# A change to a kernel

A Trainium2 kernel in Tile for eight cores. Each change is traced through the code before it is run; then its result is given, and at the end why.

## The inputs

From the reference program:

~~~python
D_MODEL = 2048
BATCH = 1
SEQ = 256
DEPTH = 1
D_MIX = D_MODEL
A_WIDTH = D_MIX // 2
A_HEADS = 8
A_HEAD_DIM = A_WIDTH // A_HEADS
IDX_HEADS = 16
IDX_DIM = 64
TOPK_MAX = 256
Q_BLOCK = 64
B_WIDTH = D_MIX - A_WIDTH
B_HEADS = 4
B_KEY_WIDTH = B_WIDTH // 2
B_DK = B_KEY_WIDTH // B_HEADS
B_DV = B_WIDTH // B_HEADS
GATE_RANK = 16
GATE_TEMP = 16.0
CHUNK = 64
NUM_BUCKETS = 32
MAX_DISTANCE = 128
EPS = 1e-6
IN_WIDTHS = (A_WIDTH, A_WIDTH, A_WIDTH, A_WIDTH,
             IDX_HEADS * IDX_DIM, IDX_DIM, IDX_HEADS,
             B_KEY_WIDTH, B_KEY_WIDTH, B_WIDTH, B_WIDTH,
             GATE_RANK)
IN_COLS = sum(IN_WIDTHS)
kernel_name = "hymba_dsa_gla_adaln_trunk"
_drawn_inputs = setup_float32
def setup_float32(seed: int = 0) -> dict:
    key = jax.random.key(0)
    ks = jax.random.split(key, 12)
    f32 = jnp.float32
    nrm = lambda k, shape, s: jax.random.normal(k, shape, f32) * s
    return {
        "x": nrm(ks[0], (BATCH, SEQ, D_MODEL), 1.0),
        "c": nrm(ks[1], (BATCH, D_MODEL), 1.0),
        "w_ada": nrm(ks[2], (DEPTH, D_MODEL, 3 * D_MODEL), 0.5 * D_MODEL ** -0.5),
        "b_ada": nrm(ks[3], (DEPTH, 3 * D_MODEL), 0.02),
        "norm_g": 1.0 + nrm(ks[4], (DEPTH, D_MODEL), 0.02),
        "w_in": nrm(ks[5], (DEPTH, D_MODEL, IN_COLS), D_MODEL ** -0.5),
        "w_alpha_up": nrm(ks[6], (DEPTH, GATE_RANK, B_KEY_WIDTH), GATE_RANK ** -0.5),
        "b_alpha": nrm(ks[7], (DEPTH, B_KEY_WIDTH), 0.02),
        "gla_g": 1.0 + nrm(ks[8], (DEPTH, B_DV), 0.02),
        "w_out": nrm(ks[9], (DEPTH, D_MIX, D_MODEL), D_MIX ** -0.5),
        "rel_bias": nrm(ks[10], (NUM_BUCKETS, A_HEADS), 0.5),
        "final_g": 1.0 + nrm(ks[11], (D_MODEL,), 0.02),
    }
def setup_float32(seed=0):
    import zlib
    import numpy as np
    out = dict(_drawn_inputs(seed))
    spreads = {}
    factors = {'b_ada': 3.811,
     'norm_g': 7.565,
     'b_alpha': 30.617,
     'gla_g': 33.376,
     'rel_bias': 3.618,
     'final_g': 8.644}
    for name, (base, spread) in spreads.items():
        noise = np.random.default_rng([zlib.crc32(name.encode()), seed]).standard_normal(out[name].shape)
        drawn = base * np.exp(spread * noise) if base else spread * noise
        out[name] = __import__('jax').numpy.asarray(drawn.astype(out[name].dtype))
    for name, factor in factors.items():
        out[name] = (out[name] * factor).astype(out[name].dtype)
    return out
def setup_inputs():
    return {k: jnp.asarray(v).astype(jnp.bfloat16) for k, v in setup_float32(0).items()}
~~~

## The kernel

This version passes the check below. Parts that the changes do not touch are left out, as marked.

~~~python
import math
import numpy as np
from concourse import bass, mybir
from concourse import libnrt as L
BF = mybir.dt.bfloat16
F32 = mybir.dt.float32
SYNC = mybir.DependencyInfo(mybir.DependencyClass.Sync, mybir.DependencyReason.DATA)
ACT = mybir.ActivationFunctionType
OP = mybir.AluOpType
AX = mybir.AxisListType
GROUPS = [list(range(8))]
EIGHT = ("core_a", "core_b", "hbm")
NEG = -(2.0 ** 100)
TAKEN = -(2.0 ** 127)
# ... lines 15 to 20 stand in the diff
        "w_out": (None, None, EIGHT),
        "rel_bias": (None, EIGHT),
        "final_g": (EIGHT,),
    }
def bucket_bounds():
    d = np.arange(256)
    df = np.maximum(d, 1).astype(np.float32)
    large = 16 + (np.log(df / np.float32(16)) / np.float32(math.log(8.0)) * np.float32(16)).astype(np.int32)
    large = np.minimum(large, 31)
    return np.where(d < 16, d, large)
def onehot_table():
    b = bucket_bounds()
    t = np.zeros((33, 384), np.float32)
    for j in range(383):
        d = 255 - j
        if d >= 0:
            t[b[d], j] = 1.0
        else:
            t[32, j] = 1.0
    return t
def selection_table():
    t = np.zeros((128, 32), np.float32)
    for p in range(128):
        t[p, p % 32] = 1.0
    return t
def head_table():
    t = np.zeros((16, 16), np.float32)
    for c in range(4):
        for e in range(2):
            for g in range(2):
                t[4 * (2 * g + c // 2) + 2 * (c % 2) + e, 4 * c + 2 * g + e] = 1.0
    return t
def causal_table():
    t = np.where(np.arange(256)[None, :] <= np.arange(256)[:, None], 0.0, NEG).astype(np.float32)
    return t.reshape(2, 8, 16, 256).transpose(1, 0, 2, 3).reshape(256, 256).astype(mybir.dt.np(BF))
def decay_table():
    tri = np.zeros((128, 128), np.float32)
    for c in (0, 64):
        tri[c:c + 64, c:c + 64] = -np.triu(np.ones((64, 64)))
    mid, last = tri[:, [31, 95]], tri[:, [63, 127]]
    return np.concatenate([tri - np.repeat(mid, 64, axis=1), last - mid, last, mid], axis=1)
def packed_table():
    t = np.zeros((8, 128, 183), np.float32)
    t[:, :, 0:32] = selection_table()
    t[:, :, 32:166] = decay_table()
    t[:, 0:16, 166:182] = head_table()
    t[0::2, :, 182] = 128.0 ** -0.5
    t[1::2, :, 182] = 1.0
    return t.reshape(1024, 183)
def peer(arm, r):
    phys = L.logical_to_physical_core_id(arm.logical - arm.logical % 8 + r, arm.node_id_4)
    pa = L.PhysicalAddress.from_phys(phys, node_id=arm.node_id_4)
    return dict(pid=pa.pnc, routing_id=pa.rid, dma_engine_mask=L.get_dma_mask_from_physical(arm.pa.phys, phys))
def arrivals(arm, r):
    phys = L.logical_to_physical_core_id(arm.logical - arm.logical % 8 + r, arm.node_id_4)
    return L.get_dma_mask_from_physical(phys, arm.pa.phys).bit_count()
def kernel(tc, ins, outs):
    nc = tc.nc
    with (
        tc.sbuf_pool(name="sb", bufs=1) as sb,
        tc.tile_pool(name="ps", bufs=8, space=bass.MemoryType.PSUM) as ps,
        tc.tile_pool(name="dr", bufs=1, space=bass.MemoryType.DRAM) as dr,
    ):
# ... lines 84 to 90 stand in the diff
    pair = pid // 2
    PE, DVE, ACTE, POOL, SP = (nc.tensor, nc.vector, nc.scalar, nc.gpsimd, nc.sync)
    onehot_d = nc.inline_tensor(onehot_table().astype(mybir.dt.np(BF)), name="onehot_tab")
    pack_d = nc.inline_tensor(packed_table(), name="pack_tab")
    causal_d = nc.inline_tensor(causal_table(), name="causal_tab")
    def bank(name):
        return ps.tile([128, 512], F32, name=name, tag="b")
    def bank16(name):
        return ps.tile([128, 1024], BF, name=name, tag="b")
# ... lines 100 to 112 stand in the diff
    vv = tile("vv", [128, 2, 2, 128], BF)
    gg = tile("gg", [128, 2, 256])
    msk = tile("msk", [32, 256], BF)
    mall = tile("mall", [128, 2, 256], BF)
    ssrow = tile("ssrow", [1, 256])
    ssall = tile("ssall", [2, 256])
    mixb = tile("mixb", [128, 256], BF)
    mixball = tile("mixball", [128, 8, 256], BF)
    mixa = tile("mixa", [128, 2, 128], BF)
# ... lines 122 to 134 stand in the diff
            for r in range(8):
                sent[r] += LINC
            return cc.remote_dma_broadcast_einops(dst, src, remote_sem=sem, local_sem=LOC, **pat)
        def exchange(sem, bufs, sends):
            for arm in tc.SwitchCoreId([E.Pool], n=128):
                me = arm.logical % 8
                n = 0
                for r, dst, src in sends(me):
                    to = peer(arm, r)
                    cc.remote_dma(dst, src, remote_sem=sem, local_sem=LOC, **to)
                    n += to["dma_engine_mask"].bit_count()
                if arm.logical < 8:
                    sent[me] += n
                total = sum(arrivals(arm, s) for s in range(8) for r, _, _ in sends(s) if r == me)
                if total:
                    cc.wait_inc(sem, total, acquire=bufs)
        flow = []
        def paced(inst, depth=3):
# ... lines 153 to 176 stand in the diff
        DVE.memset(ones32[:], 1.0)
        meanw = tile("meanw", [2, 128])
        DVE.memset(meanw[:], 1.0 / 256.0)
        eps = tile("eps", [128, 1])
# ... lines 181 to 322 stand in the diff
        def by_rank(a):
            return a.rearrange("p (t r q) -> p r t q", t=2, r=8)
        ACTE.copy(out=zst[:, :, 0], in_=by_rank(pz[0][:, 0:256]))
        gates["z"] = DVE.tensor_copy(out=zst[:, :, 1], in_=by_rank(pz[1][:, 0:256]))
        ACTE.copy(out=zbst[:, 0], in_=pz[0][:, 0:256])
        DVE.tensor_copy(out=zbst[:, 1], in_=pz[1][:, 0:256])
        def zq_sends(me):
            p, i = me // 2, me % 2
            return [(r, zq[:, p, :], zst[:, r].rearrange("p a b c -> p (a b c)")) for r in range(8)] if i == 0 else []
        def zb_sends(me):
            p, i = me // 2, me % 2
            return [(2 * (2 * (p % 2) + j) + e, zrx[:, p // 2], zbst[:, j])
# ... lines 335 to 364 stand in the diff
        for c in range(4):
            PE.matmul(piw[32 * c:32 * (c + 1), 0:4], lhsT=iwq[:].rearrange("h t q -> h (t q)"), rhs=hsel[:, 4 * c:4 * (c + 1)],
                      start=True, stop=True)
        iwp = tile("iwp", [128, 4])
        DVE.tensor_copy(out=iwp[:], in_=piw[:, 0:4])
        rl = tile("rl", [128, 4, 256])
        acc = tile("acc", [128, 256])
        psc = [bank(f"psc{i}") for i in range(4)]
        for g in range(2):
            for e in range(2):
                PE.matmul(psc[2 * g + e][:, 0:256], lhsT=zq[64 * e:64 * (e + 1), 2 * g:2 * g + 2, :].rearrange("p a b -> p (a b)"),
                          rhs=ikT[64 * e:64 * (e + 1), :], start=True, stop=True)
        DVE.tensor_scalar(acc[:], psc[0][:, 0:256], 0.0, iwp[:, 0:1], OP.max, OP.mult)
        for i in range(1, 4):
            ACTE.activation(rl[:, i, :], psc[i][:, 0:256], ACT.Relu)
            DVE.scalar_tensor_tensor(out=acc[:], in0=rl[:, i, :], scalar=iwp[:, i:i + 1], in1=acc[:], op0=OP.mult, op1=OP.add)
        v_proj(range(2, 4))
        ppre = bank("ppre")
        for t in range(2):
            s = slice(128 * t, 128 * (t + 1))
            PE.matmul(ppre[:, s], lhsT=baT[:, s], rhs=walpha[:], start=(t == 0), stop=False)
            PE.matmul(ppre[:, s], lhsT=ones[0:1, :], rhs=barow[:], start=False, stop=(t == 1))
        v_proj(range(4, 7))
        psel = bank("psel")
        PE.matmul(psel[0:32, 0:256], lhsT=sel, rhs=acc[:], start=True, stop=True)
        la = tile("la", [128, 256])
        lr = tile("lr", [128, 256])
        lm = tile("lm", [128, 256])
        ACTE.activation(la[:], ppre[:, 0:256], ACT.Abs)
        ACTE.activation(la[:], la[:], ACT.Exp, scale=-1.0)
        ACTE.activation(lr[:], ppre[:, 0:256], ACT.Relu, scale=-1.0)
        ACTE.activation(la[:], la[:], ACT.Ln, bias=1.0)
# ... lines 397 to 403 stand in the diff
        work = tile("work", [32, 256])
        top = tile("top", [32, 8, 8])
        DVE.tensor_tensor(work[:], psel[0:32, 0:256], causal[:], OP.add)
        for i in range(8):
            DVE.max(out=top[:, i, :], in_=work[:])
            DVE.match_replace(out=work[:], in_to_replace=top[:, i, :], in_values=work[:], imm_value=TAKEN)
        gates["m"] = DVE.tensor_scalar(msk[:], work[:], TAKEN, NEG, OP.not_equal, OP.mult)
        wo_v = ins["w_out"][0].rearrange("(k p) c -> p k c", p=128)
        for k in (8, 12, 0, 4):
            held = SP.dma_start(out=wo[:, k:k + 4, :], in_=wo_v[:, k:k + 4, :])
            if k == 8:
                after(held, "m")
            paced(held)
        v_proj(range(7, 13))
        pbc = bank("pbc")
        for t in range(2):
            PE.matmul(pbc[:, 134 * t:134 * (t + 1)], lhsT=lm[:, 128 * t:128 * (t + 1)], rhs=ntri, start=True, stop=True)
        v_proj(range(13, 16))
        bc = tile("bc", [128, 2, 134])
        ACTE.copy(out=bc[:], in_=pbc[:, 0:268].rearrange("p (a b) -> p a b", a=2))
        ACTE.copy(out=vst[:], in_=pv[:].rearrange("p (j t) -> p j t", j=2))
        def v_sends(me):
            p, i = me // 2, me % 2
            return [(2 * p + j, vv[:, i, t, :], vst[:, t, 128 * j:128 * (j + 1)]) for j in range(2) for t in range(2)]
        exchange(S_V, [vv[:]], v_sends)
        dd = tile("dd", [128, 2, 128])
        wlm = tile("wlm", [128, 3, 2, 2])
        POOL.tensor_scalar(dd[:], bc[:, :, 0:128], CLAMP, -CLAMP, OP.min, OP.max)
        ACTE.activation(wlm[:].rearrange("p w t c -> p t w c"), bc[:, :, 128:134].rearrange("p t (w c) -> p t w c", w=3), ACT.Exp, scale=1.0 / 16)
        wl = wlm[:].rearrange("p w t c -> p w (t c)")
        ddf = dd[:].rearrange("p a b -> p (a b)")
        eq = tile("eq", [128, 256])
        ek = tile("ek", [128, 256])
        ACTE.activation(ek[:], ddf, ACT.Exp, scale=-1.0 / 16)
        ACTE.activation(eq[:], ddf, ACT.Exp, scale=1.0 / 16, bias=qbias[:, 0:1])
        qt = tile("qt", [128, 256], BF)
        kt = tile("kt", [128, 256], BF)
        POOL.tensor_tensor(kt[:], ek[:], zrx[:, 1], OP.mult)
        POOL.tensor_tensor(qt[:], eq[:], zrx[:, 0], OP.mult)
        px = [bank("px0"), bank("px1")]
        columns(lambda j: (px[j][:, 0:256], True, True), wx, (0, 1), range(16))
        for j in range(2):
            ACTE.activation(xst[:, j, :], px[j][:, 0:256], ACT.Copy, scale=xscale)
        def x_sends(me):
            p, i = me // 2, me % 2
            return [(2 * p + j, qk[:, i, :], xst[:, j, :]) for j in range(2)]
        exchange(S_X, [qk[:]], x_sends)
        pkt = bank16("pkt")
        for t in range(2):
            PE.transpose(pkt[:, 128 * t:128 * (t + 1)], kt[:, 128 * t:128 * (t + 1)], ident[:])
        pat = bank("pat")
        for t in range(2):
            s = slice(128 * t, 128 * (t + 1))
            PE.matmul(pat[:, s], lhsT=kt[:, s], rhs=qt[:, s], start=True, stop=True)
        ktT = tile("ktT", [128, 2, 128], BF)
        atf = tile("atf", [128, 2, 128], BF)
        ACTE.copy(out=ktT[:], in_=pkt[:, 0:256].rearrange("p (a b) -> p a b", a=2))
        ACTE.copy(out=atf[:], in_=pat[:, 0:256].rearrange("p (a b) -> p a b", a=2))
        atm = tile("atm", [128, 2, 128], BF)
        for t in range(2):
            POOL.affine_select(out=atm[:, t, :], in_=atf[:, t, :], pattern=[[1, 128]], compare_op=OP.is_ge, fill=0.0,
                               base=0, channel_multiplier=-1)
        POOL.memset(atm[0:64, :, 64:128], 0.0)
        inc = sum(bcast(mall[:, t, :], msk[16 * t:16 * (t + 1), :], S_M, repeat="R q s -> S (R q) s") for t in range(2))
        cc.wait_inc(S_M, inc, acquire=[mall[:]])
        py = [bank("py0"), bank("py1")]
        sge = tile("sge", [128, 2, 256])
        def silu(j):
            ACTE.activation(sge[:, j, :], py[j][:, 0:256], ACT.Exp, scale=-1.0)
            ACTE.activation(sge[:, j, :], sge[:, j, :], ACT.Ln, bias=1.0)
            ACTE.activation(sge[:, j, :], sge[:, j, :], ACT.Exp, scale=-1.0)
            DVE.tensor_tensor(gg[:, j, :], py[j][:, 0:256], sge[:, j, :], OP.mult)
        y_of = lambda j: (py[j][:, 0:256], True, True)
        columns(y_of, wy, (1,), range(0, 4))
        pu = [bank("pu0"), bank("pu1")]
        uw = tile("uw", [128, 3, 128])
        for j in range(3):
            lo = 64 * (j % 2)
            o = 64 * (j - j % 2)
            PE.matmul(pu[j % 2][:, o:o + 128], lhsT=ktT[lo:lo + 64, j // 2, :], rhs=vv[lo:lo + 64, 1, j // 2, :],
                      start=True, stop=True)
            ACTE.activation(uw[:, j, :], pu[j % 2][:, o:o + 128], ACT.Copy, scale=wl[:, 0, j:j + 1])
        stm = tile("stm", [128, 3, 128], BF)
        for j in range(1, 3):
            DVE.scalar_tensor_tensor(out=uw[:, j, :], in0=uw[:, j - 1, :], scalar=wl[:, 1, j:j + 1],
                                     in1=uw[:, j, :], op0=OP.mult, op1=OP.add)
        DVE.tensor_tensor(stm[:], uw[:], wl[:, 2, 1:4].unsqueeze(2).to_broadcast([128, 3, 128]), OP.mult)
        columns(y_of, wy, (1,), range(4, 16))
        silu(1)
        columns(y_of, wy, (0,), range(0, 4))
        po = bank("po")
        for t in range(2):
            s = slice(128 * t, 128 * (t + 1))
            PE.matmul(po[:, s], lhsT=vv[:, 1, t, :], rhs=atm[:, t, :], start=(t == 0), stop=False)
        for j in (1, 2, 3):
            s = slice(64 * j, 64 * (j + 1))
            PE.matmul(po[:, s], lhsT=stm[:, j - 1, :], rhs=qt[:, s], start=False, stop=(j == 3))
# ... lines 501 to 503 left out
        ACTE.copy(out=gcf[:], in_=glag[:])
        ACTE.activation(osq[:], po[:, 0:256], ACT.Square)
        columns(y_of, wy, (0,), range(4, 8))
        pss = bank("pss")
        PE.matmul(pss[0:1, 0:256], lhsT=ones[:, 0:1], rhs=osq[:], start=True, stop=True)
        ACTE.copy(out=ssrow[:], in_=pss[0:1, 0:256])
        ACTE.activation(osb[:], po[:, 0:256], ACT.Copy, scale=gcf[:, 0:1])
        def s_sends(me):
            p, i = me // 2, me % 2
            return [(2 * p + j, ssall[i:i + 1, :], ssrow[:]) for j in range(2)]
        exchange(S_SS, [ssall[:]], s_sends)
        nmx = tile("nmx", [128, 2])
        sm = tile("sm", [128, 2])
        pr = tile("pr", [128, 384], BF)
        dg = tile("dg", [128, 2, 128], BF)
        pT = tile("pT", [128, 384], BF)
        lsl = [slice(0, 128), slice(128, 384)]
        plg = [bank("plg0"), bank("plg1")]
        for t in range(2):
            n = 128 * (t + 1)
            PE.matmul(plg[t][:, 0:n], lhsT=ident[:], rhs=tb[:, 256 - n:256], start=True, stop=False)
            PE.matmul(plg[t][:, 0:n], lhsT=qk[:, 0, 128 * t:128 * (t + 1)], rhs=qk[:, 1, 0:n], start=False, stop=False)
            PE.matmul(plg[t][:, 0:n], lhsT=ident[:], rhs=mall[:, t, 0:n], start=False, stop=True)
        for t in range(2):
            n = 128 * (t + 1)
            DVE.tensor_reduce(nmx[:, t:t + 1], plg[t][:, 0:n], AX.X, OP.max, negate=True)
            ACTE.activation(pr[:, lsl[t]], plg[t][:, 0:n], ACT.Exp, bias=nmx[:, t:t + 1], accum_out=sm[:, t:t + 1])
        columns(y_of, wy, (0,), range(8, 16))
        silu(0)
        pgt = bank("pgt")
        for k in range(16):
            for h in range(2):
                PE.matmul(pgt[:, h:h + 1], lhsT=wg[:, k, 128 * h:128 * (h + 1)], rhs=cT[:, k:k + 1],
                          start=(k == 0 and h == 0), stop=False)
        for h in range(2):
            PE.matmul(pgt[:, h:h + 1], lhsT=brow[0:1, 2, 128 * h:128 * (h + 1)], rhs=ones[0:1, 0:1],
                      start=False, stop=(h == 1))
        pms = bank("pms")
        PE.matmul(pms[:, 0:256], lhsT=meanw[:], rhs=ssall[:], start=True, stop=True)
        rr = tile("rr", [128, 256])
        ACTE.activation(rr[:], pms[:, 0:256], ACT.Ln, bias=eps[:, 0:1])
        ACTE.activation(rr[:], rr[:], ACT.Exp, scale=-0.5)
        og = tile("og", [128, 256])
        DVE.tensor_tensor(og[:], osb[:], gg[:, 1, :], OP.mult)
        gtc = tile("gtc", [128, 2])
        gdg = tile("gdg", [128, 2, 128], BF)
        ACTE.copy(out=gtc[:], in_=pgt[:, 0:2])
        for t in range(2):
            DVE.reciprocal(sm[:, t:t + 1], sm[:, t:t + 1])
            DVE.tensor_scalar(dg[:, t, :], ident[:], sm[:, t:t + 1], None, OP.mult)
        for h in range(2):
            DVE.tensor_scalar(gdg[:, h, :], ident[:], gtc[:, h:h + 1], None, OP.mult)
        DVE.tensor_tensor(mixb[:], og[:], rr[:], OP.mult)
        cc.wait_inc(S_MB, bcast(mixball[:], mixb[:], S_MB, repeat="R p f -> S p R f"), acquire=[mixball[:]])
        ppt = [bank("ppt0"), bank("ppt1")]
        poa = [bank("poa0"), bank("poa1")]
        for t in range(2):
            n = 128 * (t + 1)
            for b in range(t + 1):
                PE.matmul(ppt[t][:, 128 * b:128 * (b + 1)], lhsT=pr[:, 128 * (t + b):128 * (t + b + 1)], rhs=dg[:, t, :],
                          start=(b == 0), stop=(b == t))
            ACTE.copy(out=pT[:, lsl[t]], in_=ppt[t][:, 0:n])
        pg = bank("pg")
        PE.matmul(pg[:, 0:256], lhsT=ones[:], rhs=gdg[:].rearrange("p a b -> p (a b)"), start=True, stop=False)
        PE.matmul(pg[:, 256:512], lhsT=ones[0:1, :], rhs=fgrow[:], start=False, stop=True)
        gbc = tile("gbc", [128, 256], BF)
        fgb = tile("fgb", [128, 256])
        wog = tile("wog", [128, 16, 256], BF)
        ACTE.copy(out=gbc[:], in_=pg[:, 0:256])
        ACTE.copy(out=fgb[:], in_=pg[:, 256:512])
        def gate(k):
            DVE.tensor_tensor(wog[:, k:k + 4, :], wo[:, k:k + 4, :], gbc[:].unsqueeze(1).to_broadcast([128, 4, 256]), OP.mult)
        for t in range(2):
            for b in range(t + 1):
                PE.matmul(poa[t][:, 0:128], lhsT=vv[:, 0, b, :], rhs=pT[:, 128 * (t + b):128 * (t + b + 1)],
                          start=(b == 0), stop=(b == t))
            DVE.tensor_tensor(mixa[:, t, :], poa[t][:, 0:128], gg[:, 0, 128 * t:128 * (t + 1)], OP.mult)
            sem = (S_MA0, S_MA1)[t]
            cc.wait_inc(sem, bcast(mixaall[t][:], mixa[:, t, :], sem, repeat="R p f -> S p R f"), acquire=[mixaall[t][:]])
        for k in (8, 12, 0, 4):
# ... lines 584 to 590 stand in the diff
        wo_b(0)
        wo_b(1)
        zsq = tile("zsq", [128, 256], BF)
        fs = tile("fs", [128, 2])
        res = tile("res", [128, 2, 2048], BF)
        out_v = out[0].rearrange("(t p) d -> p t d", p=128)
        for t in range(2):
            for r in range(8):
                PE.matmul(pyo[t][:, 0:256], lhsT=mixaall[t][:, r, :], rhs=wog[:, r, :], start=False, stop=(r == 7))
            ACTE.activation(zsq[:], pyo[t][:, 0:256], ACT.Square, accum_out=zssall[t][:, 0:1])
            def q_sends(me):
                return [(0, zssall[t][:, me:me + 1], zssall[t][:, 0:1])] if me else []
            def o_sends(me):
                return [(0, zall[t][:, me], zall[t][:, 0])] if me else []
            exchange((S_Q0, S_Q1)[t], [zssall[t][:]], q_sends)
            DVE.tensor_tensor(zall[t][:, 0, :], pyo[t][:, 0:256], fgb[:], OP.mult)
            exchange((S_O0, S_O1)[t], [zall[t][:]], o_sends)
        for t in range(2):
            DVE.tensor_reduce(fs[:, t:t + 1], zssall[t][:], AX.X, OP.add)
            ACTE.activation(fs[:, t:t + 1], fs[:, t:t + 1], ACT.Ln, scale=1.0 / 2048, bias=eps[:, 0:1])
            ACTE.activation(fs[:, t:t + 1], fs[:, t:t + 1], ACT.Exp, scale=-0.5)
            r_v = res[:, t, :].rearrange("p (r c) -> p r c", r=8)
            DVE.tensor_scalar(r_v[:, 0:6], zall[t][:, 0:6], fs[:, t:t + 1], None, OP.mult)
            ACTE.activation(r_v[:, 6:8], zall[t][:, 6:8], ACT.Copy, scale=fs[:, t:t + 1])
            SP.dma_start(out=out_v[:, t, :], in_=res[:, t, :])
        for arm in tc.SwitchCoreId([E.Pool], n=128):
            cc.wait_inc(LOC, sent[arm.logical % 8], block_collective=True)
~~~

## The check

Each version is built for the chip and then run in the instruction-level simulator with its race detector on. The run must end, and the outputs must be finite and agree with the reference within bounds. A version can fail by a data race, a semaphore race, a deadlock, NaN or inf, wrong values, a read of memory that it has not written, or a refusal by the build. The simulator fills memory that was never written with NaN and refuses most reads of bytes that still belong to an earlier tile. Tile gives a tile its slot at its first write; tiles of one tag take their slots in the order in which the code first writes them, while other ready work may be reordered; a deadlock over slots is found when the kernel is built.

## Change 1, to the kernel above

~~~diff
--- before.py
+++ after.py
@@ -15,6 +15,8 @@
 CLAMP = 16.0 * 80.0
 def input_shard_spec():
     return {
+        "x": (None, None, EIGHT),
+        "norm_g": (None, EIGHT),
         "w_alpha_up": (None, None, ("core_a", "core_b")),
         "b_alpha": (None, ("core_a", "core_b")),
         "gla_g": (None, "hbm"),
@@ -84,7 +86,6 @@
         body(tc, nc, ins, outs[0], sb, ps, dr)
 def body(tc, nc, ins, out, sb, ps, dr):
     pid = nc.sync.partition_id()
-    pid_pe = nc.tensor.partition_id()
     pid_act = nc.scalar.partition_id()
     pid_ve = nc.vector.partition_id()
     par = pid % 2
@@ -100,13 +101,16 @@
     def tile(name, shape, dt=F32):
         return sb.tile(shape, dt, name=name)
     modc = tile("modc", [128, 4])
-    modall = tile("modall", [128, 8, 4])
+    hown = tile("hown", [128, 2, 256], BF)
+    hT = [tile(f"hT{b}", [128, 8, 256], BF) for b in range(2)]
+    ssx = tile("ssx", [128, 2])
+    ssxall = tile("ssxall", [128, 8, 2])
     zst = tile("zst", [128, 8, 2, 2, 16])
     zq = tile("zq", [128, 4, 64])
     zbst = tile("zbst", [128, 2, 256])
     zrx = tile("zrx", [128, 2, 256])
-    wsl = tile("wsl", [128, 2, 112], BF)
-    ws = tile("ws", [128, 8, 224], BF)
+    wsl = tile("wsl", [128, 2, 96], BF)
+    ws = tile("ws", [128, 8, 192], BF)
     xst = tile("xst", [128, 2, 256])
     qk = tile("qk", [128, 2, 256])
     vst = tile("vst", [128, 2, 256], BF)
@@ -122,13 +126,13 @@
     mixaall = [tile(f"mixaall{t}", [128, 8, 128], BF) for t in range(2)]
     zall = [tile(f"zall{t}", [128, 8, 256], BF) for t in range(2)]
     zssall = [tile(f"zssall{t}", [128, 8]) for t in range(2)]
-    shared = [t[:] for t in (modall, ws, zq, zrx, qk, vv, mall, ssall, mixball, *mixaall, *zall, *zssall)]
+    shared = [t[:] for t in (ssxall, *hT, ws, zq, zrx, qk, vv, mall, ssall, mixball, *mixaall, *zall, *zssall)]
     E = mybir.EngineType
     with (
         tc.manual_schedule(engines={E.PE, E.DVE, E.Activation, E.Pool, E.SP}),
-        tc.collective(replica_groups=GROUPS, shared_outs=shared, sems=16) as cc,
+        tc.collective(replica_groups=GROUPS, shared_outs=shared, sems=18) as cc,
     ):
-        (S_WS, S_MOD, S_Z, S_ZB, S_X, S_V, S_M, S_SS, S_MB, S_MA0, S_MA1, S_O0, S_O1, S_Q0, S_Q1, LOC) = cc.sems
+        (S_XS, S_H0, S_H1, S_WS, S_Z, S_ZB, S_X, S_V, S_M, S_SS, S_MB, S_MA0, S_MA1, S_O0, S_O1, S_Q0, S_Q1, LOC) = cc.sems
         sent = {r: 0 for r in range(8)}
         LINC = POOL.remote_dma_broadcast_local_sem_inc
         def bcast(dst, src, sem, **pat):
@@ -153,24 +157,29 @@
             if len(flow) >= depth:
                 tc.add_manual_dep(inst.ins, flow[-depth], SYNC, reason="bounded number of loads in flight")
             flow.append(inst.ins.name)
-        x_sb = tile("x_sb", [128, 2, 2048], BF)
-        x_v = ins["x"][0].rearrange("(t p) d -> p t d", p=128)
-        ACTE.dma_start(out=x_sb[:, 0, :], in_=x_v[:, 0, :])
-        ACTE.dma_start(out=x_sb[:, 1, :], in_=x_v[:, 1, :])
+        x_sb = tile("x_sb", [128, 2, 256], BF)
+        crow = tile("crow", [16, 128], BF)
         brow = tile("brow", [1, 3, 256], BF)
         gcol = tile("gcol", [128, 2], BF)
         onehot = tile("onehot", [33, 384], BF)
         relb = tile("relb", [32, 1], BF)
+        ACTE.dma_start(out=crow[:], in_=ins["c"][0].rearrange("(k p) -> k p", p=128))
+        ACTE.dma_start(out=x_sb[:], in_=ins["x"][0].rearrange("(t p) d -> p t d", p=128))
         ACTE.preload_act_table_set("natural_log_exp_and_others")
-        crow = tile("crow", [16, 128], BF)
-        SP.dma_start(out=crow[:], in_=ins["c"][0].rearrange("(k p) -> k p", p=128))
         w_ada = ins["w_ada"][0].rearrange("(k p) c -> p k c", p=128)
         w_in = ins["w_in"][0].rearrange("(k p) c -> p k c", p=128)
+        w_in_b = ins["w_in"][0].rearrange("(r b p) c -> p b r c", b=2, p=128)
         wss = tile("wss", [128, 16, 2, 256], BF)
         for kk in range(0, 16, 4):
             for j in range(2):
                 paced(SP.dma_start(out=wss[:, kk:kk + 4, j, :],
                                    in_=w_ada[:, kk:kk + 4, bass.ds(pid * 256 + 2048 * j, 256)]), 5)
+            if kk == 0:
+                SP.dma_start(out=brow[:], in_=ins["b_ada"].rearrange("o (j c) -> o j c", j=3)[:, :, bass.ds(pid * 256, 256)])
+            if kk == 4:
+                SP.dma_start(out=gcol[:], in_=ins["norm_g"][0].rearrange("(k p) -> p k", p=128))
+        SP.dma_start(out=wsl[:, :, 0:80], in_=w_in[:, bass.ds(pid * 2, 2), 5120:5200])
+        SP.dma_start(out=wsl[:, :, 80:96], in_=w_in[:, bass.ds(pid * 2, 2), 8272:8288])
         ones = tile("ones", [128, 128], BF)
         DVE.memset(ones[:], 1.0)
         ones32 = tile("ones32", [128, 128])
@@ -181,142 +190,114 @@
         DVE.memset(eps[:], 1e-6)
         qbias = tile("qbias", [128, 1])
         DVE.memset(qbias[:], -0.5 * math.log(128.0))
-        DVE.memset(wsl[:, :, 80:96], 0.0)
         ident = tile("ident", [128, 128], BF)
         POOL.affine_select(out=ident[:], in_=ones[:], pattern=[[-1, 128]], compare_op=OP.is_equal, fill=0.0,
                            base=0, channel_multiplier=1)
         relw = tile("relw", [33, 128], BF)
         POOL.memset(relw[:], NEG)
+        walpha = tile("walpha", [32, 128], BF)
+        POOL.memset(walpha[:], 0.0)
+        ident32 = tile("ident32", [128, 128])
+        DVE.tensor_copy(out=ident32[:], in_=ident[:])
+        sq = tile("sq", [128, 2, 256], BF)
+        for t in range(2):
+            ACTE.activation(sq[:, t, :], x_sb[:, t, :], ACT.Square, accum_out=ssx[:, t:t + 1])
+        cc.wait_inc(S_XS, bcast(ssxall[:], ssx[:], S_XS, repeat="R p f -> S p R f"), acquire=[ssxall[:]])
         for t in range(2):
             POOL.memset(zssall[t][:], 0.0)
             POOL.memset(zall[t][:], 0.0)
-        ident32 = tile("ident32", [128, 128])
-        DVE.tensor_copy(out=ident32[:], in_=ident[:])
         wz, wx, wv, wy, wg, wo = (tile(n, [128, 16, 256], BF) for n in ("wz", "wx", "wv", "wy", "wg", "wo"))
-        def load(dst, src, off, ks=(0, 4, 8, 12)):
+        def load(dst, off, ks=(0, 4, 8, 12)):
             for k in ks:
-                paced(SP.dma_start(out=dst[:, k:k + 4, :], in_=src[:, k:k + 4, bass.ds(off, 256)]))
+                paced(SP.dma_start(out=dst[:, k:k + 4, :], in_=w_in_b[:, k // 8, k % 8:k % 8 + 4, bass.ds(off, 256)]))
         wz_off = pair * 256 + par * 1104 + 4096
-        SP.dma_start(out=wsl[:, :, 0:80], in_=w_in[:, bass.ds(pid * 2, 2), 5120:5200])
-        SP.dma_start(out=wsl[:, :, 96:112], in_=w_in[:, bass.ds(pid * 2, 2), 8272:8288])
-        load(wz, w_in, wz_off, (0, 4))
+        load(wz, wz_off, (0, 4))
         csig = tile("csig", [16, 128])
         ACTE.activation(csig[:], crow[:], ACT.Exp, scale=-1.0)
-        ACTE.dma_start(out=brow[:], in_=ins["b_ada"].rearrange("o (j c) -> o j c", j=3)[:, :, bass.ds(pid_act * 256, 256)])
-        ACTE.dma_start(out=gcol[:], in_=ins["norm_g"][0].rearrange("(k p) -> p k", p=128)[:, bass.ds(pid_act * 2, 2)])
-        ACTE.dma_start(out=relb[:], in_=ins["rel_bias"][:, :])
         DVE.tensor_scalar(csig[:], csig[:], 1.0, None, OP.add)
         DVE.reciprocal(csig[:], csig[:])
         cact_r = tile("cact_r", [16, 128], BF)
         DVE.tensor_tensor(cact_r[:], csig[:], crow[:], OP.mult)
-        sq = tile("sq", [128, 2048], BF)
-        ssx = tile("ssx", [128, 2])
+        pxt = bank16("pxt")
+        for t in range(2):
+            for b in range(2):
+                PE.transpose(pxt[:, 256 * b + 128 * t:256 * b + 128 * (t + 1)], x_sb[:, t, 128 * b:128 * (b + 1)], ident[:])
+        pcg = bank16("pcg")
+        PE.transpose(pcg[:, 0:16], cact_r[:], ident[0:16, 0:16])
+        cT = tile("cT", [128, 16], BF)
+        DVE.tensor_copy(out=cT[:], in_=pcg[:, 0:16])
         rsx = tile("rsx", [128, 2])
         rdg = tile("rdg", [128, 2, 128])
-        rbc = tile("rbc", [128, 2, 128])
-        uT = tile("uT", [128, 16, 256])
-        cT = tile("cT", [128, 16], BF)
-        pts = {}
-        prb = [None, None]
-        def transposes(t):
-            for h in range(2):
-                pt = pts[t, h] = bank16(f"pxt{t}{h}")
-                for k in range(8):
-                    kk = 8 * h + k
-                    PE.transpose(pt[:, 128 * k:128 * (k + 1)], x_sb[:, t, 128 * kk:128 * (kk + 1)], ident[:])
-        def rstd(t):
-            ACTE.activation(sq[:], x_sb[:, t, :], ACT.Square, accum_out=ssx[:, t:t + 1])
-            ACTE.activation(rsx[:, t:t + 1], ssx[:, t:t + 1], ACT.Ln, scale=1.0 / 2048, bias=eps[:, 0:1])
-            ACTE.activation(rsx[:, t:t + 1], rsx[:, t:t + 1], ACT.Exp, scale=-0.5)
-        def spread(t):
+        rbc = tile("rbc", [128, 256])
+        uT = tile("uT", [128, 2, 256])
+        DVE.tensor_reduce(rsx[:], ssxall[:].rearrange("p r t -> p t r"), AX.X, OP.add)
+        ACTE.activation(rsx[:], rsx[:], ACT.Ln, scale=1.0 / 2048, bias=eps[:, 0:1])
+        ACTE.activation(rsx[:], rsx[:], ACT.Exp, scale=-0.5)
+        for t in range(2):
             DVE.tensor_scalar(rdg[:, t, :], ident32[:], rsx[:, t:t + 1], None, OP.mult)
-            prb[t] = bank(f"prb{t}")
-            PE.matmul(prb[t][:, 0:128], lhsT=ones32[:], rhs=rdg[:, t, :], start=True, stop=True)
-        def spread_copy(t):
-            DVE.tensor_copy(out=rbc[:, t, :], in_=prb[t][:, 0:128])
-        def scaled(t, h):
-            DVE.tensor_tensor(uT[:, 8 * h:8 * h + 8, 128 * t:128 * (t + 1)],
-                              pts[t, h][:].rearrange("p (k c) -> p k c", k=8),
-                              rbc[:, t, :].unsqueeze(1).to_broadcast([128, 8, 128]), OP.mult)
-        transposes(0)
-        rstd(0)
-        rstd(1)
+        prb = bank("prb")
+        PE.matmul(prb[:, 0:256], lhsT=ones32[:], rhs=rdg[:].rearrange("p a b -> p (a b)"), start=True, stop=True)
+        DVE.tensor_copy(out=rbc[:], in_=prb[:, 0:256])
+        DVE.tensor_tensor(uT[:], pxt[:, 0:512].rearrange("p (b c) -> p b c", b=2),
+                          rbc[:].unsqueeze(1).to_broadcast([128, 2, 256]), OP.mult)
+        POOL.tensor_copy(out=relw[0:32, :], in_=relb[:].to_broadcast([32, 128]))
+        ACTE.dma_start(out=relb[:], in_=ins["rel_bias"][:, :])
         pack = tile("pack", [128, 183])
         causal = tile("causal", [32, 256], BF)
         barow = tile("barow", [1, 128], BF)
         glag = tile("glag", [128, 1], BF)
-        walpha = tile("walpha", [16, 128], BF)
         fgrow = tile("fgrow", [1, 256], BF)
         ACTE.dma_start(out=onehot[:], in_=onehot_d[:, :])
         ACTE.dma_start(out=pack[:], in_=pack_d[bass.ds(pid_act * 128, 128), :])
         ACTE.dma_start(out=causal[:], in_=causal_d[bass.ds(pid_act * 32, 32), :])
         ACTE.dma_start(out=barow[:], in_=ins["b_alpha"][:, :])
         ACTE.dma_start(out=glag[:], in_=ins["gla_g"].rearrange("o p -> p o"))
-        ACTE.dma_start(out=walpha[:], in_=ins["w_alpha_up"][0])
+        ACTE.dma_start(out=walpha[16:32, :], in_=ins["w_alpha_up"][0])
         ACTE.dma_start(out=fgrow[:], in_=ins["final_g"].rearrange("(o p) -> o p", o=1))
         sel, ntri, hsel, xscale = pack[:, 0:32], pack[:, 32:166], pack[0:16, 166:182], pack[:, 182:183]
-        pcg = bank16("pcg")
-        PE.transpose(pcg[:, 0:16], cact_r[:], ident[0:16, 0:16])
-        DVE.tensor_copy(out=cT[:], in_=pcg[:, 0:16])
-        spread(0)
-        transposes(1)
-        spread_copy(0)
-        scaled(0, 0)
-        spread(1)
-        scaled(0, 1)
-        spread_copy(1)
-        scaled(1, 0)
-        scaled(1, 1)
-        POOL.tensor_copy(out=relw[0:32, :], in_=relb[:].to_broadcast([32, 128]))
         pmod = bank("pmod")
-        warm = bank("warm")
         for k in range(16):
             for j in range(2):
                 for h in range(2):
                     c = 2 * j + h
                     PE.matmul(pmod[:, c:c + 1], lhsT=wss[:, k, j, 128 * h:128 * (h + 1)], rhs=cT[:, k:k + 1],
                               start=(k == 0 and c == 0), stop=(k == 15 and c == 3))
-            if k == 0:
+            if k == 3:
                 for j in range(2):
                     for h in range(2):
                         PE.matmul(pmod[:, 2 * j + h:2 * j + h + 1], lhsT=brow[0:1, j, 128 * h:128 * (h + 1)],
                                   rhs=ones[0:1, 0:1], start=False, stop=False)
-            if k in (11, 15):
-                for w in range(2):
-                    PE.matmul(warm[:], lhsT=wss[:, k, 0, 0:128], rhs=wss[:, k - w].rearrange("p a b -> p (a b)"),
-                              start=True, stop=True)
         DVE.scalar_tensor_tensor(out=modc[:, 0:2], in0=pmod[:, 2:4], scalar=1.0, in1=gcol[:], op0=OP.add, op1=OP.mult)
         made = DVE.tensor_copy(out=modc[:, 2:4], in_=pmod[:, 0:2])
-        cc.wait_inc(S_MOD, bcast(modall[:], modc[:], S_MOD, repeat="R p f -> S p R f"), acquire=[modall[:]])
+        gates = {"h": made}
+        def after(inst, gate):
+            tc.add_manual_dep(inst.ins, gates[gate].ins.name, SYNC, reason="leave the queues to the exchange")
+        DVE.tensor_scalar(hown[:, 0, :], uT[:, 0, :], modc[:, 0:1], modc[:, 2:3], OP.mult, OP.add)
+        ACTE.activation(hown[:, 1, :], uT[:, 1, :], ACT.Identity, bias=modc[:, 3:4], scale=modc[:, 1:2])
+        for b in range(2):
+            sem = (S_H0, S_H1)[b]
+            cc.wait_inc(sem, bcast(hT[b][:], hown[:, b, :], sem, repeat="R p f -> S p R f"), acquire=[hT[b][:]])
+        cc.wait_inc(S_WS, bcast(ws[:], wsl[:].rearrange("p a c -> p (a c)"), S_WS, repeat="R p f -> S p R f"), acquire=[ws[:]])
+        warm = bank("warm")
+        for w in range(6):
+            PE.matmul(warm[:], lhsT=wss[:, w, 0, 0:128], rhs=wss[:, w].rearrange("p a b -> p (a b)"), start=True, stop=True)
         pb = bank("pb")
         PE.matmul(pb[:, 0:384], lhsT=relw[:], rhs=onehot[:], start=True, stop=True)
         brep = tile("brep", [128, 384], BF)
-        gates = {"mod": made}
-        def after(inst, gate):
-            tc.add_manual_dep(inst.ins, gates[gate].ins.name, SYNC, reason="leave the queues to the exchange")
-        held = SP.dma_start(out=wz[:, 8:12, :], in_=w_in[:, 8:12, bass.ds(wz_off, 256)])
-        after(held, "mod")
+        bd = dr.tile([128, 384], BF, name="bd")
+        wv_off = pair * 256 + par * 4176 + 2048
+        held = SP.dma_start(out=wz[:, 8:12, :], in_=w_in_b[:, 1, 0:4, bass.ds(wz_off, 256)])
+        after(held, "h")
         paced(held)
-        load(wz, w_in, wz_off, (12,))
-        wv_off = pair * 256 + par * 4176 + 2048
-        load(wv, w_in, wv_off)
-        bd = dr.tile([128, 384], BF, name="bd")
-        hT = tile("hT", [128, 16, 256], BF)
-        for k in range(16):
-            a1 = modall[:, k // 2, k % 2:k % 2 + 1]
-            b1 = modall[:, k // 2, 2 + k % 2:3 + k % 2]
-            if k in (1, 6, 10, 13):
-                POOL.tensor_scalar(hT[:, k, :], uT[:, k, :], a1, b1, OP.mult, OP.add)
-            elif k in (2, 5, 8, 12, 15):
-                ACTE.activation(hT[:, k, :], uT[:, k, :], ACT.Identity, bias=b1, scale=a1)
-            else:
-                DVE.tensor_scalar(hT[:, k, :], uT[:, k, :], a1, b1, OP.mult, OP.add)
-        cc.wait_inc(S_WS, bcast(ws[:], wsl[:].rearrange("p a c -> p (a c)"), S_WS, repeat="R p f -> S p R f"), acquire=[ws[:]])
+        load(wz, wz_off, (12,))
+        load(wv, wv_off, (0, 4))
+        def h(k):
+            return hT[k // 8][:, k % 8, :]
         def columns(ps_of, w, js, ks):
             for k in ks:
                 for j in js:
                     p, first, last = ps_of(j)
-                    PE.matmul(p, lhsT=w[:, k, 128 * j:128 * (j + 1)], rhs=hT[:, k, :],
+                    PE.matmul(p, lhsT=w[:, k, 128 * j:128 * (j + 1)], rhs=h(k),
                               start=(k == 0 and first), stop=(k == 15 and last))
         pz = [bank("pz0"), bank("pz1")]
         columns(lambda j: (pz[j][:, 0:256], True, True), wz, (0, 1), range(16))
@@ -335,30 +316,31 @@
                     for j in range(2) for e in range(2)] if i == 1 else []
         exchange(S_Z, [zq[:]], zq_sends)
         exchange(S_ZB, [zrx[:]], zb_sends)
-        wx_off = pair * 256 + par * 1024
-        held = SP.dma_start(out=wx[:, 0:4, :], in_=w_in[:, 0:4, bass.ds(wx_off, 256)])
+        held = SP.dma_start(out=wv[:, 8:12, :], in_=w_in_b[:, 1, 0:4, bass.ds(wv_off, 256)])
         after(held, "z")
         paced(held)
-        load(wx, w_in, wx_off, (4, 8, 12))
+        load(wv, wv_off, (12,))
+        load(wx, pair * 256 + par * 1024)
         for off, j in ((7248, 1), (3072, 0)):
             for k in (0, 8):
-                paced(SP.dma_start(out=wy[:, k:k + 8, 128 * j:128 * (j + 1)], in_=w_in[:, k:k + 8, bass.ds(pid * 128 + off, 128)]))
+                paced(SP.dma_start(out=wy[:, k:k + 8, 128 * j:128 * (j + 1)],
+                                   in_=w_in_b[:, k // 8, :, bass.ds(pid * 128 + off, 128)]))
         psm = bank("psm")
         for k in range(16):
-            PE.matmul(psm[0:112, 0:256], lhsT=ws[:, k // 2, 112 * (k % 2):112 * (k % 2 + 1)], rhs=hT[:, k, :],
+            PE.matmul(psm[0:96, 0:256], lhsT=ws[:, k % 8, 96 * (k // 8):96 * (k // 8 + 1)], rhs=h(k),
                       start=(k == 0), stop=(k == 15))
         ikT = tile("ikT", [128, 256])
         iwq = tile("iwq", [16, 2, 16])
-        baT = tile("baT", [16, 256], BF)
+        baT = tile("baT", [32, 256], BF)
         DVE.tensor_copy(out=iwq[:].unsqueeze(2), in_=psm[64:80, 0:256].rearrange("h (t r q) -> h t r q", t=2, r=8)[:, :, bass.ds(pid_ve, 1), :])
         for e in range(2):
             ACTE.copy(out=ikT[64 * e:64 * (e + 1), :], in_=psm[0:64, 0:256])
-        ACTE.copy(out=baT[:], in_=psm[96:112, 0:256])
+        ACTE.copy(out=baT[:], in_=psm[64:96, 0:256])
         pv = bank("pv")
         def v_proj(ks):
             for k in ks:
                 for t in range(2):
-                    PE.matmul(pv[:, 256 * t:256 * (t + 1)], lhsT=hT[:, k, 128 * t:128 * (t + 1)], rhs=wv[:, k, :],
+                    PE.matmul(pv[:, 256 * t:256 * (t + 1)], lhsT=h(k)[:, 128 * t:128 * (t + 1)], rhs=wv[:, k, :],
                               start=(k == 0 and t == 0), stop=(k == 15 and t == 1))
         v_proj(range(0, 2))
         piw = bank("piw")
@@ -397,7 +379,8 @@
         POOL.tensor_tensor(lm[:], la[:], lr[:], OP.add)
         ACTE.copy(out=brep[:], in_=pb[:, 0:384])
         SP.dma_start(out=bd[:], in_=brep[:])
-        load(wg, w_ada, pid * 256 + 4096)
+        for k in range(0, 16, 4):
+            paced(SP.dma_start(out=wg[:, k:k + 4, :], in_=w_ada[:, k:k + 4, bass.ds(pid * 256 + 4096, 256)]))
         tb = tile("tb", [128, 256], BF)
         skew = bd[:].rearrange("p j -> (p j)")[127:127 + 383 * 128].rearrange("(p j) -> p j", j=383)
         SP.dma_start(out=tb[:], in_=skew[:, 0:256])
@@ -584,7 +567,7 @@
             gate(k)
         pyo = [bank("pyo0"), bank("pyo1")]
         def wo_b(t):
-            PE.matmul(pyo[t][:, 0:256], lhsT=ident[:], rhs=x_sb[:, t, bass.ds(pid_pe * 256, 256)], start=True, stop=False)
+            PE.matmul(pyo[t][:, 0:256], lhsT=ident[:], rhs=x_sb[:, t, :], start=True, stop=False)
             for r in range(8):
                 PE.matmul(pyo[t][:, 0:256], lhsT=mixball[:, r, 128 * t:128 * (t + 1)], rhs=wog[:, 8 + r, :],
                           start=False, stop=False)
~~~

### Trace

1. The hunks in order.
- Spec: "x" and "norm_g" are sharded eight ways on the last axis.
- `pid_pe` is dropped.
- Tiles: `modall` goes. `hown`, `hT[0..1]`, `ssx`, `ssxall` come. `wsl`/`ws` go from 112/224 to 96/192 columns.
- Collective: 18 semaphores, with S_XS, S_H0, S_H1 added and S_MOD removed.
- Loads: `x_sb` is [128,2,256], `crow` moves to ACT, `brow`/`gcol` move to SP, `wsl` moves earlier.
- Middle: `walpha` gets 32 partitions, sums of squares are broadcast, `load` uses `w_in_b`, one bank `pxt` replaces four, the `relw` copy and the `relb` load change place, `hT` is gathered.
- Later: the `wv`/`wx` loads are reordered, `psm` has 96 rows, `baT` has 32, `wg` is loaded inline, `wo_b` indexes `x_sb[:, t, :]`.

2. Semaphores. The unpack names S_XS, S_H0, S_H1, S_WS, S_Z, S_ZB, S_X, S_V, S_M, S_SS, S_MB, S_MA0, S_MA1, S_O0, S_O1, S_Q0, S_Q1, LOC: 18, matching `sems=18`. Each new one has one broadcast and one wait. LOC accounting runs through `sent` in `bcast`, so the added broadcasts are counted by the same line, `sent[r] += LINC`.

3. Does the shard layout agree with the k order? Core r holds x columns 256r to 256r+255; block b covers 256r+128b+p. `hT[b][:, r]` receives `hown[:, b]`. `h(k)` with k=0 is b=0, r=0, rows 0–127; k=9 is b=1, r=1, rows 384–511; k=15 is b=1, r=7, rows 1920–2047. `w_in_b` is "(r b p) c -> p b r c", and `load` takes `k // 8, k % 8:k % 8 + 4`. For k=12 that is b=1, r=4..7. The held loads at 8:12 use `1, 0:4`. The `wy` loads with k=0 and 8 take all eight r. These agree.

4. Do `ws` columns match? `wsl` takes row blocks 2·pid and 2·pid+1, which are b=0 and b=1 of r=pid. `psm` reads `ws[:, k % 8, 96 * (k // 8):...]`, the same r and b. Columns 0–79 and 80–95 of `wsl` are both written by SP before the broadcast, so removing the memset leaves nothing unwritten.

5. `baT` is now `psm[64:96]`: rows 0–15 are the index weights and rows 16–31 the gate projection. `walpha` rows 0–15 come from `POOL.memset(walpha[:], 0.0)` and rows 16–31 from the later DMA of `w_alpha_up`, so the extra products are zero times finite values. The PSUM read starts at partition 64 and spans 32. `iwq` still reads `psm[64:80]`. Sound.

6. Norm. `ssx` holds partial sums over 256 columns for t=0 and t=1; `ssxall` [128,8,2] is viewed "p r t -> p t r" and reduced over r, giving [128,2]. The scale 1/2048 matches the full width. `rdg` as 256 columns of `prb` gives row p's value on each column, and `rbc` [128,256] multiplies `pxt` viewed as two blocks of 256. The transposes write `256*b + 128*t`, so the block order matches. `ident`, used there, is written by Pool earlier; `ident32` is written before `rdg` reads it.

7. Modulation. `gcol` is the whole local shard, 256 values as [128,2]. `brow` uses `pid`, the SP register, on an SP DMA. `modc` columns 0:2 and 2:4 are used as scale and bias for blocks 0 and 1 in the two `hown` writes. `pmod` starts at k=0, c=0, and the bias lands at k=3 with `start=False`; the columns are disjoint within the group, and the flag stays on the first matmul only, as the Trainium skill's PSUM page wants.

8. Banks. Tag "b" has eight slots. First writes run `pxt`, `pcg`, `prb`, `pmod`, `warm`, `pb`, `pz0`, `pz1`: eight. `psm`, `pv` and `piw` then need slots that `pxt`, `pcg`, `prb`, `pmod` and `warm` have given up. `pb` is read late by `ACTE.copy(out=brep[:], in_=pb[:, 0:384])`, with `pv`, `psc0..3`, `ppre` and `psel` also live: eight, while `piw` is freed by `iwp` and `psm` by its three copies. No cycle appears.

9. Residual. `x_sb[:, t, :]` is the core's own 256 columns, and the output block r is columns 256r, so `wo_b` keeps its meaning without `pid_pe`.

10. The moved bias read. The new text has, in this order, `POOL.tensor_copy(out=relw[0:32, :], in_=relb[:].to_broadcast([32, 128]))` and then `ACTE.dma_start(out=relb[:], in_=ins["rel_bias"][:, :])`. Who writes `relb` before the copy? The tile is declared beside `x_sb`; the old load after `csig` is deleted, and the hunk's early ACT loads are only `crow` and `x_sb`. The SP loads before the copy write `wss`, `brow`, `gcol`, `wsl` and `wz`. Lines left unprinted between hunks there are shown whole as context, and none names `relb`. So the DMA is the only writer and it is traced after the reader.

11. Could tracking still order the load first? Dependencies follow the tile's access history in trace order, so the pair becomes a write after a read: the DMA is held until the Pool copy is done. The copy has no producer to wait for. Its 32×1 bf16 source has never been written, nor has the tile a slot from a first write. Every schedule has this order, since the reversed edge fixes it. Were the read allowed, `relw` rows 0–31 would be NaN and `pb`, `brep`, `tb` and the logits would follow.

12. Remaining new accesses. `warm` reads `wss[:, w]` for w=0..5, loaded before `pmod`. The `hown` second block on ACT takes pointer scale and bias. `gates["h"]` is `made`, defined before the held load; "z" and "m" are still set. `wg` is loaded with the old offsets. Nothing further fails.

13. Weighing. The gather layout, semaphore counts and banks close; the one fault is `relb` read ahead of its only write, certain on every schedule. The forecast is a read of never-written memory, met at the Pool copy before any NaN can travel to the logits; a build complaint about a tile without a slot is a lesser possibility.

Verdict before the run: it reads memory that it has not written, or goes out of bounds (chance of passing: 4 in 100).

### Result

The version read memory that it had not written, or went out of bounds.

~~~text
concourse.bass_interp.WorkerFailure: Worker process crashed during simulation: 1 (exit code 1), 3 (exit code 1), 8 (exit code 1)
Worker 1 raised RuntimeError: Attempt to read data for sbuf tensor relb_148 (id: 41) accessed memory that's uninitialized
(The other workers' errors are in this exception's `raised`, and on stderr.)
~~~

## Trying a fix

Steps 10 and 11 found this fault: the message's uninitialized SBUF tensor relb_148 is `relb`, read by the Pool copy into `relw[0:32, :]` before its only writer, the ACT load of `rel_bias`, is traced. Worker 1 reports it. A repair has to put that load ahead of the copy.

~~~diff
--- before.py
+++ after.py
@@ -241,6 +241,6 @@
         DVE.tensor_tensor(uT[:], pxt[:, 0:512].rearrange("p (b c) -> p b c", b=2),
                           rbc[:].unsqueeze(1).to_broadcast([128, 2, 256]), OP.mult)
+        ACTE.dma_start(out=relb[:], in_=ins["rel_bias"][:, :])
         POOL.tensor_copy(out=relw[0:32, :], in_=relb[:].to_broadcast([32, 128]))
-        ACTE.dma_start(out=relb[:], in_=ins["rel_bias"][:, :])
         pack = tile("pack", [128, 183])
         causal = tile("causal", [32, 256], BF)
~~~

With the load traced first, the Pool copy becomes a read after a write and waits for it, so `relw` rows 0 to 31 hold the bias. Pool's later sends stand behind that wait, but the load depends on nothing they deliver beyond the norm exchange already sent, so no cycle forms. Semaphores, banks and shapes are unchanged. The remaining risk is a fault in the gathered layout or in the reuse of exchange semaphores that the early stop hid. Chance of passing: 80 in 100.

The patched version passed the check.

The run confirms that tracing the `relb` load before the Pool copy ends the uninitialized read, and that nothing hidden behind it fails in the simulator; the patched version was not run on a chip. The patch cures the fault and keeps the rest of the change. Pool now waits for that load at the copy, ahead of its later sends. The gather and the new layouts passed together, so no hunk is proven alone.

## Why change 1 failed

Tile derives dependencies from each tile's access history in traced order, so a read is held for a load only if the load is traced first. Before the change the `rel_bias` load stood after `csig`, well ahead of the copy, and that order protected it.

A chip would be harmed too, by the code alone: the copy would spread whatever bytes lay in `relb` into `relw`, and through `pb`, `brep`, `bd` and `tb` into the attention logits. Not run on a chip.

The trace in hindsight. The forecast was right. Step 10 decided it, by asking who writes `relb` before the copy and finding one writer, traced later; step 11 adds that the order of tracing fixes the direction of the edge.

Step 8's first count holds: `pxt`, `pcg`, `prb`, `pmod`, `warm`, `pb`, `pz0`, `pz1` are eight. Its second list also has eight names, but they are not all live together: the matmul into `psel` reads `acc`, which is complete only after `psc0..3` have been read. `psm` is freed by four copies, one into `iwq`, two into `ikT` and one into `baT`, not by three. Both slips leave its conclusion standing.

Step 10 is loose in calling lines unprinted: the four lines between those two hunks, from `DVE.memset(ones32[:], 1.0)` to `eps = tile("eps", [128, 1])`, are printed in the kernel above, and none names `relb`, so its conclusion stands. The pass of the patched version settles the banks and gather layout for the simulator.

To carry over. When a change moves a write of a tile or its reader in a Tile kernel, check that the write of each moved tile is still traced before its first read, because the dependency follows the order in which the code issues the two.
